# A change to a kernel

A Trainium2 kernel in raw Bass. Each change is traced through the code before it is run; then its result is given, and at the end why.

## The inputs

From the reference program:

~~~python
D_MODEL = 1024
BATCH = 1
SEQ = 512
DEPTH = 2
N_EVEN = (DEPTH + 1) // 2
N_ODD = DEPTH // 2
EPS = 1e-6
ROPE_THETA = 10000.0
NEG_INF = -1e30
TINY = 1e-30
FORCE_SCORE = 1e9
Q_BLOCK = 128
S5_WIDTH = D_MODEL // 2
S5_GROUP = 16
S5_GROUPS = S5_WIDTH // S5_GROUP
S5_STATE = 64
DT_MIN = 1e-3
DT_MAX = 1e-1
MLA_HEADS = 4
MLA_NOPE = 128
MLA_ROPE = 64
MLA_V = 128
MLA_WIDTH = MLA_HEADS * MLA_V
MLA_KV_RANK = D_MODEL // 4
MLA_Q_RANK = 3 * MLA_KV_RANK
EVEN_SPLITS = (S5_WIDTH, S5_WIDTH, MLA_Q_RANK, MLA_KV_RANK, MLA_ROPE, MLA_WIDTH)
EVEN_IN = sum(EVEN_SPLITS)
EVEN_MIX = S5_WIDTH + MLA_WIDTH
NSA_HEADS = 8
NSA_GROUPS = 2
NSA_REP = NSA_HEADS // NSA_GROUPS
NSA_DIM = 128
NSA_WIDTH = NSA_HEADS * NSA_DIM
NSA_KV = NSA_GROUPS * NSA_DIM
CMP_LEN = 32
CMP_STRIDE = 16
CMP_HIDDEN = 256
SEL_BLOCK = 64
SEL_TOP = 16
SEL_Q_CHUNK = 32
WINDOW = 512
ODD_SPLITS = (NSA_WIDTH, NSA_KV, NSA_KV, NSA_KV, NSA_KV, NSA_KV, NSA_KV, 3 * NSA_HEADS, NSA_WIDTH)
~~~

The reference program's inputs, by name, type and shape:

~~~text
x: float32 [1, 512, 1024]
c: float32 [1, 1024]
positions: int32 [1, 512]
pre_norm_g: float32 [2, 1024]
post_norm_g: float32 [2, 1024]
w_ada: float32 [2, 1024, 3072]
b_ada: float32 [2, 3072]
ev_w_in: float32 [1, 1024, 2624]
ev_lam_re: float32 [1, 32, 64]
ev_lam_im: float32 [1, 32, 64]
ev_log_dt: float32 [1, 32]
ev_b_re: float32 [1, 32, 64, 16]
ev_b_im: float32 [1, 32, 64, 16]
ev_c_re: float32 [1, 32, 16, 64]
ev_c_im: float32 [1, 32, 16, 64]
ev_d_skip: float32 [1, 32, 16]
ev_w_glu: float32 [1, 512, 512]
ev_b_glu: float32 [1, 512]
ev_q_norm_g: float32 [1, 768]
ev_kv_norm_g: float32 [1, 256]
ev_w_uq: float32 [1, 768, 768]
ev_w_ukv: float32 [1, 256, 1024]
ev_w_out: float32 [1, 1024, 1024]
od_w_in: float32 [1, 1024, 3608]
od_cmp_k_pe: float32 [1, 32, 128]
od_cmp_k_w1: float32 [1, 4096, 256]
od_cmp_k_w2: float32 [1, 256, 128]
od_cmp_v_pe: float32 [1, 32, 128]
od_cmp_v_w1: float32 [1, 4096, 256]
od_cmp_v_w2: float32 [1, 256, 128]
od_w_out: float32 [1, 1024, 1024]
~~~

## The kernel

This version passes the check below. Parts that the changes do not touch are left out, as marked.

~~~python
import concourse.bass as bass
from concourse import mybir
from contextlib import ExitStack
import math
import numpy as np
F32 = mybir.dt.float32
F32R = mybir.dt.float32r
I32 = mybir.dt.int32
ALU = mybir.AluOpType
ACT = mybir.ActivationFunctionType
AX = mybir.AxisListType
P = 128
S = 512
NT = S // P
D = 1024
KD = D // P
# ... lines 17 to 20 left out
NG, NH, NP_ = 32, 16, 64
L = 8
NC = S // L
TAPS = L + 1
# ... lines 25 to 28 left out
HN, GN, REP, DN = 8, 2, 4, 128
NW = HN * DN
OD_KC, OD_VC, OD_KS, OD_VS, OD_KW, OD_VW = (NW + i * GN * DN for i in range(6))
OD_GATE = NW + 6 * GN * DN
OD_Z = OD_GATE + 3 * HN
NSCALE = DN ** -0.5
CL, CS, CH = 32, 16, 256
# ... lines 36 to 41 stand in the diff
TWO_PI = 2 * math.pi
PI_A = 6.28125
# ... lines 44 to 50 stand in the diff
Kc_done Kc_act T_zero T_stored W1_ready G_ready
pj_done pj_act th_act z_pool u_stored u_back V_done z_dve zero_ready
Xs_ready Y_done Y_act y_stored y_back y_skip y_sq y_arg y_tanh y_gelu glu_done glu_act ya_ready
cq_msq cq_rstd cq_scaled cqT_done cqT_act q_done q_act kv_done kv_act rope_done
s_done s_max s_exp s_scaled pt_done pt_act pt_dve o_dve out_done out_sq out_msq out_rstd out_gpg gpg_done gpg_ready
out_res kc_ready hid_done hid_tanh hid_sq hid_arg hid_ready cmp_done cmp_act cmp_rope cs_done cs_sub cs_exp cs_scaled
cpt_done cpt_act gate_act gate_ready stored v_act rope1 hT_dve pv_done mrow_act mcol_done macc_done msum_done mod1_ready kz_ready hidT_done hidT_act gT_done pad_ready rot_ready r8_ready wo_used w1_used w_hi w_lo mix_hi mix_lo h_full h_hi h_lo gate_w""".split()
def build_trunk(nc, t):
    with ExitStack() as ctx:
        def sb(name, shape, dt=F32):
            return ctx.enter_context(nc.sbuf_tensor(name, shape, dt))
        sem = {n: ctx.enter_context(nc.semaphore(n)) for n in SEMS}
        bank = [ctx.enter_context(nc.psum_tensor(f"bank{i}", [P, 512], F32)) for i in range(8)]
        ident = sb("ident", [P, P])
# ... lines 65 to 69 left out
        rows = sb("rows", [P, P])
        perows = sb("perows", [2 * CL, DN])
        peT = sb("peT", [P, 2 * CL])
        col = sb("col", [P, V_N])
        cst = sb("cst", [P, 4])
        mod = sb("mod", [P, 2, 24])
        pre = sb("pre", [P, 2, KD])
        gcol = sb("gcol", [P, 2, KD])
        sc = sb("sc", [P, KD])
        sct = sb("sct", [P, KD])
        hbg = sb("hbg", [P, 4])
        st1 = sb("st1", [P, 64])
        smax, ssum, srec = sb("smax", [P, 4]), sb("ssum", [P, 4]), sb("srec", [P, 4])
        halfpi = sb("halfpi", [P, 1])
# ... lines 84 to 86 left out
        xr = sb("xr", [P, NT, D])
# ... lines 88 to 90 left out
        hT, hTr = sb_split("hT", [P, KD, S])
        ring, ringr = sb_split("ring", [P, RING, SLOT])
        wgate, wgater = sb_split("wgate", [P, KD, 3 * HN])
        wgate_hi = sb("wgate_hi", [P, KD, 3 * HN], F32R)
        l0s, l0sr = sb_split("l0s", [P, SLOT])
        wkpe = l0s[:, 0:KD * P].rearrange("p (k n) -> p k n", k=KD)
        tabM = l0s[:, KD * P:].rearrange("p (a n) -> p a n", a=2)
# ... lines 98 to 125 left out
        NPW = 2 * TAPS + 2 * L + 2 * L + 3
        small = at(oT, NPW + 18, NP_)
        iP, iF, iC, iX = 0, 2 * TAPS, 2 * TAPS + 2 * L, 2 * TAPS + 4 * L
        st = at(oH, NPW, NG)
# ... lines 130 to 147 left out
        cqt = xr
# ... lines 149 to 153 left out
        mixT = at(oGT, KD, S)
        Pm, PT = at(oD + 1024, 3, S), at(oH + 2048, 2, S)
        rtmp = at(oH + 3072, 2, S)
        ra, rk = at(oU + 2048, S), at(oU + 2560, S)
        posb = at(oU + 3072, S)
        posi = posb.bitcast(I32)
# ... lines 160 to 177 left out
        mix1 = at(25200, KD, S)
        xn1 = at(14336, NT, D)
        hlo1, hlo1r = mix1, at_r("hlo1_r", 25200, KD, S)
        mixr = [at_r("mix0_r", oGT, KD, S), hlo1r]
# ... lines 182 to 191 left out
        def ada(l, j0, j1):
            for j in range(j0, j1):
                use(("ada", l, j), [(slice(0, 256), cols(t["w_ada"][l], 0, KD, 256 * j, 256 * j + 256))], (KD, 256))
        def colchunks(key, w, c0, n, r0=0, nk=KD):
# ... lines 196 to 229 left out
        def loaded_count(n):
            return 16 * sum(npieces[m] for m in range(n % RING, n + 1, RING))
        def slot(key):
            n = order[key]
            nk, w = loads[n][2]
            return ring[:, n % RING, 0:nk * w].rearrange("p (k n) -> p k n", k=nk)
# ... lines 236 to 240 left out
        def lo(key):
            nk, w = loads[order[key]][2]
            return ringr[:, order[key] % RING, 0:nk * w].rearrange("p (k n) -> p k n", k=nk)
# ... lines 244 to 260 left out
        def w_ready(eng, key):
            eng.wait_ge(sem[f"w_loaded{order[key] % RING}"], loaded_count(order[key]))
        scr_u = nc.dram_tensor("scr_u", (NG, NH, L, NC), F32, kind="Internal").ap()
        scr_y = nc.dram_tensor("scr_y", (NG, NH, L, NC), F32, kind="Internal").ap()
# ... lines 265 to 269 left out
        dtc = st1[0:32, 60:61]
        xin = t["x"][0].rearrange("(i p) d -> p i d", p=P)
# ... lines 272 to 305 left out
            if kind in ("wout0", "wout1"):
                l = int(kind[-1])
                return ("wo_used", 3 * l + key[1] + 1) if key[1] < 3 else ("out_done", NT * (l + 1))
            if kind == "w1":
                return ("w1_used", 3 * key[1] + key[2] + 1) if key[2] < 3 else ("hid_done", key[1] + 1)
            return "pj_done", NJ0 + max(n for n, x in enumerate(PJ1) if x != ("gate",) and weights1(x) == key) + 1
# ... lines 312 to 324 stand in the diff
            for i in range(NT):
                sp.wait_ge(sem["out_res"], NT + i + 1)
                sp.dma_start(out[i], xr[:, i, :]).then_inc(sem["stored"], 16)
            sp.wait_ge(sem["stored"], 16 * NT)
        @block.gpsimd
        def _(pool):
            g = nc.gpsimd
            chain = [0]
            def link(ins):
                chain[0] += 1
                ins.then_inc(sem["pool_chain"], 1)
                pool.wait_ge(sem["pool_chain"], chain[0])
            link(g.memset(ident[:], 0.0))
            g.affine_select(out=ident[:], in_=ident[:], compare_op=ALU.not_equal, fill=1.0, base=0,
# ... lines 339 to 344 left out
            g.memset(ones[:], 1.0).then_inc(sem["masks_ready"], 1)
            g.memset(neghalf[:], -0.5).then_inc(sem["masks_ready"], 1)
            link(g.memset(cmaskb[:], 0.0))
            g.affine_select(out=cmaskb[:], in_=cmaskb[:], compare_op=ALU.is_ge, fill=NEG, base=0,
                            pattern=[[-1, P]], channel_multiplier=1).then_inc(sem["masks_ready"], 1)
            link(g.memset(cmpmask[:], 0.0))
            g.affine_select(out=cmpmask[:], in_=cmpmask[:], compare_op=ALU.is_ge, fill=NEG, base=-(CL - 1),
                            pattern=[[P, NT], [-CS, NCMP]], channel_multiplier=1).then_inc(sem["masks_ready"], 1)
            link(g.memset(valid[:], 1.0))
            g.affine_select(out=valid[:], in_=valid[:], compare_op=ALU.is_ge, fill=0.0, base=-(CL - 1),
                            pattern=[[P, NT]], channel_multiplier=1).then_inc(sem["masks_ready"], 1)
            pool.wait_ge(sem["ident_ready"], 2)
            g.tensor_copy(identb[:], ident[:]).then_inc(sem["masks_ready"], 1)
            pool.wait_ge(sem["masks_ready"], 2)
# ... lines 359 to 362 left out
            def residual(l):
                for i in range(NT):
# ... lines 365 to 367 left out
                    if l == 0 and i == 0:
                        pool.wait_ge(sem["x_loaded"], 32)
                    g.tensor_tensor(xr[:, i, :], xr[:, i, :], (otmp, otmp1)[l][:, i % 2, :], ALU.add).then_inc(sem["out_res"], 1)
# ... lines 371 to 379 left out
            def silu2(z, tanh, n, first, f0=0):
                for f in range(f0, f0 + n):
                    pool.wait_ge(sem["th_act"], first + f - f0 + 1)
                    link(g.tensor_scalar(tanh[:, f % 2, :], tanh[:, f % 2, :], 1.0, None, ALU.add))
# ... lines 384 to 393 left out
            residual(1)
        @block.scalar
        def _(act):
            a = nc.scalar
            chain = [0]
            def link(ins):
# ... lines 400 to 407 stand in the diff
                   (V_KVN, t["ev_kv_norm_g"].rearrange("l (k p) -> (l k) p", p=P)),
                   (V_BGLU, t["ev_b_glu"].rearrange("l (k p) -> (l k) p", p=P)),
                   (V_DSK, t["ev_d_skip"][0].rearrange("(k a) h -> k (a h)", k=4))]
            for r, src in vec:
# ... lines 412 to 420 stand in the diff
            act.dma_start(BA[64:128], t["ev_b_im"][0].rearrange("g p h -> p g h")).then_inc(sem["s5_loaded"], 16)
            act.dma_start(CN[:, :, 0:64], t["ev_c_re"][0].rearrange("(f a) h p -> (a h) f p", f=4)).then_inc(sem["s5_loaded"], 16)
            act.dma_start(CN[:, :, 64:128], t["ev_c_im"][0].rearrange("(f a) h p -> (a h) f p", f=4)).then_inc(sem["s5_loaded"], 16)
            for e in range(2):
                act.dma_start(wkpe[:, :, 64 * e:64 * e + 64], cols(ev_in, 0, KD, EV_KPE, EV_KPE + RO)).then_inc(sem["small_w_loaded"], 16)
# ... lines 426 to 440 stand in the diff
                        act.wait_ge(sem["x_loaded"], 16)
                    if l == 1:
                        act.wait_ge(sem["out_res"], i + 1)
                        act.wait_ge(sem["out_sq"], 2 * NT)
                        if i:
                            act.wait_ge(sem["ssq_done"], NT + i)
                    a.activation((hT[:, 2 * i:2 * i + 2, :] if l == 0 else sqj).rearrange("p k n -> p (k n)"), xr[:, i, :], ACT.Square, accum_out=ssx[:, i:i + 1]).then_inc(sem["ssq_done"], 1)
# ... lines 448 to 470 stand in the diff
                src = bank[2 + b][0:64, 0:32 * n].rearrange("p (a g) -> p a g", g=NG)
                a.copy(st[0:64, 16 * b:16 * b + n, :], src).then_inc(sem["st_act"], 1)
                a.copy(st[64:128, 16 * b:16 * b + n, :], src).then_inc(sem["st_act"], 1)
            act.wait_ge(sem["CT_done"], 1)
            c1 = C1.rearrange("p g h -> p (g h)")
            a.copy(c1[0:64, :], bank[6][0:64, :]).then_inc(sem["C_act"], 1)
            a.mul(c1[64:128, :], bank[6][64:128, :], -1.0).then_inc(sem["C_act"], 1)
            act.wait_ge(sem["BB_done"], 1)
# ... lines 479 to 485 stand in the diff
            def hT_tiles(l):
                act.wait_ge(sem["mod_ready"], 3 + 2 * l)
                for k in range(0, KD, 2):
                    act.wait_ge(sem["xT_done"], KD * l + k + 1)
                    a.activation((hT, hlo1)[l][:, k, :], bank[k % 4][:, :], ACT.Identity, bias=mod[:, l, k:k + 1],
                                 scale=pre[:, l, k:k + 1]).then_inc(sem["hT_act"], 1)
# ... lines 492 to 499 left out
            def z_tile(n, b, z, tanh, f, zn):
# ... lines 501 to 504 left out
                a.activation(tanh[:, zn % 2, :], b[:, :], ACT.Tanh, scale=0.5).then_inc(sem["th_act"], 1)
# ... lines 506 to 510 left out
            def K_blocks(hh):
                for b in range(4 * hh, 4 * hh + 4):
                    act.wait_ge(sem["Kc_done"], b + 1)
                    if b == 0:
                        act.wait_ge(sem["tab_cos"], 1)
                    if b == 4:
                        act.wait_ge(sem["T_stored"], 16 * L)
# ... lines 518 to 521 left out
                for s in range(L):
                    act.dma_start(TP[NH * s:NH * s + NH, 16 * hh:16 * hh + 16, NH * s:P],
                                  Kh[0:NH, :, 0:P - NH * s]).then_inc(sem["T_stored"], 16)
            for n, tile in enumerate(PJ0):
                if tile[0] == "u":
                    pj_wait(n)
                    f = tile[1]
                    a.copy(uTp[:, f, :].rearrange("p (s c) -> p c s", s=L),
                           bank[n % 4][:, :].rearrange("p (c s) -> p c s", s=L)).then_inc(sem["pj_act"], 1)
                    act.wait_ge(sem["pj_act"], n + 1)
                    act.dma_start(scr_u[8 * f:8 * f + 8].rearrange("g h s c -> (g h) (s c)"), uTp[:, f, :]).then_inc(sem["u_stored"], 16)
                elif tile[0] == "cq":
                    pj_wait(n)
                    if n == 4:
                        act.wait_ge(sem["xT_done"], KD)
# ... lines 537 to 543 left out
                elif tile[0] == "kpe":
# ... lines 545 to 548 left out
                    for s in range(L):
                        act.dma_start(U[NH * s:NH * s + NH, :, :], scr_u[:, :, s, :].rearrange("g h c -> h g c")).then_inc(sem["u_back"], 16)
                elif tile[0] == "za":
                    if tile[1] == 0:
                        act.wait_ge(sem["T_stored"], 32 * L)
                    z_tile(n, bank[n % 4], zaT, th, tile[1], tile[1])
                    if tile[1] == 3:
# ... lines 556 to 559 left out
                        for s in range(L):
                            act.dma_start(scr_y[:, :, s, :].rearrange("g h c -> h g c"), Yb[NH * s:NH * s + NH, :, :]).then_inc(sem["y_stored"], 16)
                        act.wait_ge(sem["y_stored"], 16 * L)
# ... lines 563 to 565 left out
            for f in range(8):
                act.wait_ge(sem["cqT_done"], f + 1)
                dst = cqT[:, f, :] if f < 6 else ckvT[:, f - 6, :]
                a.activation(dst, bank[4 + f % 4][:, :], ACT.Copy, scale=col[:, V_QN + f:V_QN + f + 1]).then_inc(sem["cqT_act"], 1)
# ... lines 570 to 572 left out
            a.activation(y2.rearrange("p f n -> p (f n)"), y2.rearrange("p f n -> p (f n)"), ACT.Tanh, scale=C_GELU).then_inc(sem["y_tanh"], 1)
# ... lines 574 to 581 left out
            for f in range(4):
                act.wait_ge(sem["glu_done"], f + 1)
                a.activation(y2[:, f, :], bank[f][:, :], ACT.Tanh, scale=0.25, bias=hbg[:, f:f + 1]).then_inc(sem["glu_act"], 1)
# ... lines 585 to 590 left out
            def attend(l, units, n0, Pb, PTb, nP, mix):
                N, per = len(units), len(units) // (MH, HN)[l]
                for n in range(N + 6):
# ... lines 594 to 597 left out
                    if n < N:
# ... lines 599 to 603 left out
                        a.activation(Pb[:, n % nP, 0:w], bank[SB[n % 3]][:, 0:w], ACT.Exp, bias=smax[:, n % 4:n % 4 + 1],
# ... lines 605 to 632 left out
            act.dma_start(th1[:, 0, :].bitcast(I32), t["positions"].to_broadcast([P, S])).then_inc(sem["pos_loaded"], 16)
# ... lines 634 to 636 left out
            sines(1, tabN[:, 1, :], tabN[:, 0, :], cst[:, 2:3], rt1[:, 0, :], rt1[:, 1, :])
            n0 = NJ0
            def hidden():
# ... lines 640 to 647 left out
                for b in range(2):
                    act.wait_ge(sem["hid_arg"], b + 1)
                    a.activation(hsq[b][0:NB], hsq[b][0:NB], ACT.Tanh, scale=C_GELU).then_inc(sem["hid_tanh"], 1)
            for n, tile in enumerate(PJ1):
# ... lines 652 to 656 left out
                if tile == ("z", 4):
# ... lines 658 to 663 left out
                    a.mul(vc[0:NCMP].rearrange("p g n -> p (g n)"), bank[5][0:NCMP, 0:GN * DN], 0.5).then_inc(sem["cmp_act"], 1)
                if tile == ("z", 6):
                    for g in range(GN):
                        act.wait_ge(sem["cs_sub"], g + 1)
                        pc = Pc[g].rearrange("p a n -> p (a n)")
                        a.activation(pc, pc, ACT.Exp).then_inc(sem["cs_exp"], 1)
# ... lines 670 to 673 left out
                elif kind == "gate":
                    a.activation(gT[0:3 * HN], b[0:3 * HN, :], ACT.Tanh, scale=0.5).then_inc(sem["gate_act"], 1)
# ... lines 676 to 686 left out
        @block.vector
        def _(dve):
            v = nc.vector
            chain = [0]
            def link(ins):
                chain[0] += 1
# ... lines 693 to 699 stand in the diff
            for r in (iF, iC):
                v.memset(small[0:32, r, :], 1.0).then_inc(sem["dve_chain"], 1)
            chain[0] += 6
            def reduce_angle(k, r, ang, absr):
                link(v.tensor_scalar(k, ang, 1.0 / TWO_PI, MAGIC, ALU.mult, ALU.add))
                link(v.tensor_scalar(k, k, MAGIC, None, ALU.subtract))
                link(v.scalar_tensor_tensor(r, k, -PI_A, ang, ALU.mult, ALU.add))
                link(v.scalar_tensor_tensor(r, k, -PI_B, r, ALU.mult, ALU.add))
# ... lines 708 to 729 stand in the diff
                    v.tensor_scalar(msx[:, i:i + 1], ssx[:, i:i + 1], 1.0 / D, EPS, ALU.mult, ALU.add).then_inc(sem["msq_done"], 1)
            def normalise(l, dst):
# ... lines 732 to 739 stand in the diff
                v.tensor_tensor(T0, a_re, b_re, ALU.mult).then_inc(sem["dve_chain"], 1)
                v.tensor_tensor(T1, a_im, b_im, ALU.mult).then_inc(sem["dve_chain"], 1)
                v.tensor_tensor(T2, a_re, b_im, ALU.mult).then_inc(sem["dve_chain"], 1)
                chain[0] += 3
                link(v.tensor_tensor(T3, a_im, b_re, ALU.mult))
                v.tensor_tensor(o_re, T0, T1, ALU.subtract).then_inc(sem["dve_chain"], 1)
                chain[0] += 1
                ins = v.tensor_tensor(o_im, T2, T3, ALU.add)
# ... lines 748 to 751 left out
            def sm(a0, n):
                return small[0:32, a0:a0 + n, :]
            def one(a0, n):
                return small[0:32, a0:a0 + 1, :].to_broadcast([32, n, NP_])
            dve.wait_ge(sem["lam_exp"], 3)
            dve.wait_ge(sem["lam_sin"], 2)
            v.tensor_tensor(sm(iP + 1, 1), sm(NPW + 9, 1), sm(NPW + 8, 1), ALU.mult).then_inc(sem["dve_chain"], 1)
            chain[0] += 1
            link(v.tensor_tensor(sm(iP + TAPS + 1, 1), sm(NPW + 9, 1), sm(NPW + 7, 1), ALU.mult))
            link(v.tensor_tensor(X(10), X(0), X(0), ALU.mult))
            link(v.tensor_tensor(X(11), X(1), X(1), ALU.mult))
            link(v.tensor_tensor(X(10), X(10), X(11), ALU.add))
            link(v.reciprocal(X(10), X(10)))
            link(v.tensor_scalar(X(11), small[0:32, iP + 1, :], 1.0, None, ALU.subtract))
            ni = small[0:32, iP + TAPS + 1, :]
            link(v.tensor_tensor(X(12), X(11), X(0), ALU.mult))
            link(v.tensor_tensor(X(13), ni, X(1), ALU.mult))
            link(v.tensor_tensor(X(12), X(12), X(13), ALU.add))
            link(v.tensor_tensor(small[0:32, iX, :], X(12), X(10), ALU.mult))
            link(v.tensor_tensor(X(12), ni, X(0), ALU.mult))
            link(v.tensor_tensor(X(13), X(11), X(1), ALU.mult))
            link(v.tensor_tensor(X(12), X(12), X(13), ALU.subtract))
            link(v.tensor_tensor(small[0:32, iX + 1, :], X(12), X(10), ALU.mult))
# ... lines 775 to 778 left out
            cmul(sm(NPW + 14, 1), sm(NPW + 15, 1), sm(NPW + 8, 1), sm(NPW + 7, 1), sm(NPW + 8, 1), sm(NPW + 7, 1), 1)
            w_re, w_im = NPW + 14, NPW + 15
            def square():
                cmul(sm(w_re, 1), sm(w_im, 1), sm(w_re, 1), sm(w_im, 1), sm(w_re, 1), sm(w_im, 1), 1)
            square()
            square()
            for base in (iF, iC):
                p, q = base, base + L
                for n in (1, 2, 4):
                    end = base == iC and n == 4
# ... lines 789 to 794 stand in the diff
            def modulation0():
                dve.wait_ge(sem["mcol_done"], 6)
                v.tensor_tensor(mod[:, 0, :], bank[1][:, 0:24], col[:, V_BADA:V_BADA + 24], ALU.add).then_inc(sem["mod_ready"], 1)
                dve.wait_ge(sem["mod_ready"], 1)
                scales(0)
            def modulation1_sums(j0, j1):
                for j in range(j0, j1):
                    key = ("ada", 1, j)
                    w_ready(dve, key)
                    link(v.tensor_scalar(macc[j], slot(key)[:, 0, :], sc[:, 0:1], None, ALU.mult))
                    for k in range(1, KD):
                        ins = v.scalar_tensor_tensor(macc[j], slot(key)[:, k, :], sc[:, k:k + 1], macc[j], ALU.mult, ALU.add)
                        if k < KD - 1:
                            link(ins)
                    ins.then_inc(sem["macc_done"], 1)
            def modulation1(d0):
                for d in range(d0, d0 + 3):
                    dve.wait_ge(sem["msum_done"], d + 1)
                    v.tensor_tensor(mod[:, 1, 4 * d:4 * d + 4], bank[MB[d // 3][d % 3]][:, 0:512:P], col[:, V_BADA + 24 + 4 * d:V_BADA + 28 + 4 * d], ALU.add).then_inc(sem["mod1_ready"], 1)
# ... lines 814 to 817 left out
            def hT_tiles(l):
                dve.wait_ge(sem["mod_ready"], 3 + 2 * l)
                for k in range(1, KD, 2):
                    dve.wait_ge(sem["xT_done"], KD * l + k + 1)
                    v.tensor_scalar((hT, hlo1)[l][:, k, :], bank[k % 4][:, :], pre[:, l, k:k + 1], mod[:, l, k:k + 1], ALU.mult, ALU.add).then_inc(sem["hT_dve"], 1)
# ... lines 823 to 831 left out
            fr = st[:, iX, :].unsqueeze(2).to_broadcast([P, NG, NH])
            fi = st[:, iX + 1, :].unsqueeze(2).to_broadcast([P, NG, NH])
# ... lines 834 to 836 left out
            link(v.tensor_tensor(Bb, Bb, tb, ALU.add))
# ... lines 838 to 848 left out
            for qq in range(4):
                if qq >= 2:
                    dve.wait_ge(sem["GT_done"], 2 * (qq - 1))
                G4 = Gc[qq % 2].rearrange("p g (s h) -> p g s h", s=L)
                T4 = tmpG[:, :, 0:L * NH].rearrange("p g (s h) -> p g s h", s=L)
                link(v.tensor_tensor(G4, powers(iP, L, qq, True), per_tap(Bb, L, qq), ALU.mult))
                link(v.tensor_tensor(T4, powers(iP + TAPS, L, qq, True), per_tap(iBb, L, qq), ALU.mult))
                v.tensor_tensor(G4, G4, T4, ALU.add).then_inc(sem["G_ready"], 1)
            dve.wait_ge(sem["C_act"], 3)
            for qq in range(4):
# ... lines 859 to 863 left out
                v.tensor_tensor(W4, W4, T4, ALU.add).then_inc(sem["W1_ready"], 1)
            for qq in range(2):
                gs = slice(16 * qq, 16 * qq + 16)
                def co(base):
                    return st[:, base:base + L, gs].rearrange("p a g -> p g a").unsqueeze(3).to_broadcast([P, 16, L, L])
                def fi_(base):
                    return st[:, base:base + L, gs].rearrange("p b g -> p g b").unsqueeze(2).to_broadcast([P, 16, L, L])
                c4 = rotc[:, gs, :].rearrange("p g (a b) -> p g a b", a=L)
                s4 = rots[:, gs, :].rearrange("p g (a b) -> p g a b", a=L)
                t4 = at(oD + 2048, 16, L, L)
                link(v.tensor_tensor(c4, co(iC), fi_(iF), ALU.mult))
                link(v.tensor_tensor(t4, co(iC + L), fi_(iF + L), ALU.mult))
                link(v.tensor_tensor(c4, c4, t4, ALU.subtract))
                link(v.tensor_tensor(s4, co(iC), fi_(iF + L), ALU.mult))
                link(v.tensor_tensor(t4, co(iC + L), fi_(iF), ALU.mult))
                link(v.tensor_tensor(s4, s4, t4, ALU.add))
            v.tensor_scalar(rots[0:64], rots[0:64], -1.0, None, ALU.mult).then_inc(sem["rot_ready"], 1)
            dve.wait_ge(sem["GT_done"], 8)
            link(v.tensor_copy(r8b, st[:, iX + 2, :].unsqueeze(2).to_broadcast([P, NG, NC])))
# ... lines 883 to 887 left out
            link(v.tensor_tensor(msq_c[:, 0:4], ssq_c[:, 0:4], ssq_c[:, 4:8], ALU.add))
            link(v.tensor_tensor(msq_c[:, 0:4], msq_c[:, 0:4], ssq_c[:, 8:12], ALU.add))
            link(v.tensor_scalar(msq_c[:, 4:8], ssq_c[:, 12:16], 1.0 / KVR, EPS, ALU.mult, ALU.add))
            v.tensor_scalar(msq_c[:, 0:4], msq_c[:, 0:4], 1.0 / QR, EPS, ALU.mult, ALU.add).then_inc(sem["cq_msq"], 1)
            for hh in range(2):
# ... lines 893 to 906 left out
                link(v.tensor_tensor(zv, zv, tv, ALU.add))
                link(v.tensor_tensor_scan(tv, r8b[:, 16 * hh:16 * hh + 16, :].rearrange("p g c -> p (g c)"), zv, 0.0, ALU.mult, ALU.add))
# ... lines 909 to 917 left out
            for f in range(4):
                v.scalar_tensor_tensor(yT[:, f, :], uTp[:, f, :], col[:, V_DSK + f:V_DSK + f + 1], yT[:, f, :], ALU.mult, ALU.add).then_inc(sem["y_skip"], 1)
            dve.wait_ge(sem["y_sq"], 1)
            yv, sv = yT.rearrange("p f n -> p (f n)"), y2.rearrange("p f n -> p (f n)")
            link(v.tensor_scalar(sv, sv, 0.044715, 1.0, ALU.mult, ALU.add))
            v.tensor_tensor(sv, sv, yv, ALU.mult).then_inc(sem["y_arg"], 1)
            dve.wait_ge(sem["y_tanh"], 1)
            v.scalar_tensor_tensor(yv, sv, 1.0, yv, ALU.add, ALU.mult).then_inc(sem["y_gelu"], 1)
            dve.wait_ge(sem["y_gelu"], 1)
            def rope(dst, x, cos, sin, q, tmp, scalar=1.0):
# ... lines 928 to 933 left out
                return v.tensor_tensor(dst, A, B, ALU.add)
            dve.wait_ge(sem["tab_cos"], 1)
            rt = (rtmp[:, 0, :], rtmp[:, 1, :])
            rope(kpT, kpT, tabM[:, 0, :], tabM[:, 1, :], 32, rt).then_inc(sem["rope_done"], 1)
# ... lines 938 to 942 left out
            for j in range(2):
                dve.wait_ge(sem["q_done"], 3 * j + 3)
                dve.wait_ge(sem["rope_done"], j + 1)
                rope(qpT[:, j, :], bank[(3 * j + 2) % 4][:, :], tabM[:, 0, :], tabM[:, 1, :], 32, rt).then_inc(sem["rope_done"], 1)
# ... lines 947 to 952 left out
            for f in range(4):
                dve.wait_ge(sem["glu_act"], f + 1)
                link(v.scalar_tensor_tensor(y2[:, f, :], y2[:, f, :], 1.0, yT[:, f, :], ALU.add, ALU.mult))
                v.scalar_tensor_tensor(mixT[:, f, :].rearrange("p (c s) -> p s c", s=L), y2[:, f, :].rearrange("p (s c) -> p s c", s=L),
                                       0.125, zaT[:, f, :].rearrange("p (c s) -> p s c", s=L), ALU.mult, ALU.mult).then_inc(sem["ya_ready"], 1)
# ... lines 958 to 960 left out
            def attend(l, units, n0, Pb, PTb, nP, heads, mix, z, gated):
                N, per = len(units), len(units) // heads
                f0 = (4, 0)[l]
                for n in range(N + 6):
# ... lines 965 to 968 left out
                    if n < N:
                        w = P * (units[n][1] + 1)
                        dve.wait_ge(sem["s_done"], n0 + n + 1)
                        v.reduce_max(smax[:, n % 4:n % 4 + 1], bank[SB[n % 3]][:, 0:w], AX.X, negate=True).then_inc(sem["s_max"], 1)
# ... lines 973 to 1002 left out
            def output(l, tmp):
                for i in range(NT):
                    dve.wait_ge(sem["out_sq"], 2 * (NT * l + i + 1))
                    link(v.tensor_tensor(mso[:, i:i + 1], sso[:, 2 * i:2 * i + 1], sso[:, 2 * i + 1:2 * i + 2], ALU.add))
                    v.tensor_scalar(mso[:, i:i + 1], mso[:, i:i + 1], 1.0 / D, EPS, ALU.mult, ALU.add).then_inc(sem["out_msq"], 1)
# ... lines 1008 to 1014 left out
            mean_squares(1)
            normalise(1, xn1)
# ... lines 1017 to 1020 left out
            dve.wait_ge(sem["pos_loaded"], 32)
            ang = th1[:, 0, :]
            link(v.tensor_copy(rt1[:, 1, :], ang.bitcast(I32)))
            link(v.tensor_scalar(ang, rt1[:, 1, :], cst[:, 0:1], None, ALU.mult))
            reduce_angle(rt1[:, 1, :], rt1[:, 0, :], ang, rt1[:, 1, :]).then_inc(sem["tab_abs"], 1)
            dve.wait_ge(sem["tab_cos"], 2)
# ... lines 1027 to 1029 left out
            for n, tile in enumerate(PJ1):
# ... lines 1031 to 1035 left out
                if kind == "cmp":
                    kv, gg = tile[1:]
                    for e in range(2):
                        ins = v.tensor_tensor(R[kv][:, CS * e:CS * e + CS, gg, :],
                                              b[:, CS * e:CS * e + CS * NCMP].rearrange("p (n l) -> p l n", l=CS),
                                              peT[:, CL * kv + CS * e:CL * kv + CS * e + CS].unsqueeze(2).to_broadcast([P, CS, NCMP]), ALU.add)
# ... lines 1042 to 1049 left out
            v.tensor_scalar(gates.rearrange("p i n -> p (i n)"), bank[6][:, 0:NT * 3 * HN], 0.5, 0.5, ALU.mult, ALU.add).then_inc(sem["gate_ready"], 1)
            split_low(dve, v, ("z", 0))
            for b in range(2):
                dve.wait_ge(sem["hid_sq"], 2 * (b + 1))
                hv, qv = hid[b][0:NB], hsq[b][0:NB]
                link(v.tensor_scalar(qv, qv, 0.044715, 1.0, ALU.mult, ALU.add))
                v.tensor_tensor(qv, qv, hv, ALU.mult).then_inc(sem["hid_arg"], 1)
            for b in range(2):
                hv, qv = hid[b][0:NB], hsq[b][0:NB]
                dve.wait_ge(sem["hid_tanh"], b + 1)
                v.scalar_tensor_tensor(hv, qv, 1.0, hv, ALU.add, ALU.mult).then_inc(sem["hid_ready"], 1)
# ... lines 1061 to 1069 left out
            for b in range(GN):
# ... lines 1071 to 1073 left out
                link(v.tensor_tensor(pc4, bank[6 + b][:, 0:496].rearrange("p (r i n) -> p r i n", r=REP, i=NT),
                                     cmpmask[:].unsqueeze(1).to_broadcast([P, REP, NT, NCMP]), ALU.add))
                link(v.reduce_max(ng, Pc[b], AX.X, negate=True))
                v.tensor_tensor(Pc[b], Pc[b], ng.unsqueeze(2).to_broadcast([P, 16, NCMP]), ALU.add).then_inc(sem["cs_sub"], 1)
                dve.wait_ge(sem["cs_exp"], b + 1)
                link(v.reduce_sum(sm_, Pc[b], AX.X))
# ... lines 1080 to 1088 left out
            attend(1, U1, N0, Pm1, PT1, 3, HN, mix1, zT, True)
            mix_low(1, 7, mix1)
            for j in range(2, 4):
                split_low(dve, v, ("wout1", j))
            output(1, otmp1)
        @block.tensor
# ... lines 1095 to 1103 stand in the diff
                for j in (2 * d, 2 * d + 1):
                    key = ("ada", 0, j)
                    w_ready(pe, key)
                    for k in range(KD):
                        ins = m.matmul(bank[7 * (d % 2)][0:1, 256 * (j % 2):256 * (j % 2) + 256], sc[:, k:k + 1], slot(key)[:, k, :],
                                       start=k == 0, stop=k == KD - 1)
                    ins.then_inc(sem["mod_done"], 1)
            def mod_cols(d):
                pe.wait_ge(sem["mrow_act"], d + 1)
                for f in range(4):
# ... lines 1114 to 1131 stand in the diff
            pe.wait_ge(sem["st_act"], 4)
# ... lines 1133 to 1139 stand in the diff
            def gate_rows(l):
                pe.wait_ge(sem["mod_ready"], 3 + 2 * l)
                if l == 0:
                    pe.wait_ge(sem["C_act"], 3)
                else:
                    pe.wait_ge(sem["out_gpg"], NT)
                for k in range(KD):
                    ins = m.matmul(bank[6 + k // 4][:, P * (k % 4):P * (k % 4) + P], gcol[:, l, k:k + 1].to_broadcast([P, P]), ident[:], start=True, stop=True)
                    if k % 4 == 3:
                        ins.then_inc(sem["gpg_done"], 1)
            def x_transposes(l, src):
                for k in range(KD):
# ... lines 1152 to 1162 left out
                    for i in range(NT):
                        if k == 0:
                            pe.wait_ge(sem["xn_ready"], NT * l + i + 1)
                        ins = m.transpose(bank[k % 4][:, P * i:P * i + P], src[:, i, P * k:P * k + P], ident[:])
# ... lines 1167 to 1171 left out
            x_transposes(0, xr)
            h_ready(0)
            def f_tile(b, w, c0, rhs=hT, nk=KD):
# ... lines 1175 to 1177 left out
            def t_tile(b, w, i, n):
                for k in range(KD):
                    ins = m.matmul(b, hT[:, k, P * i:P * i + P], w[:, k, 0:n], start=k == 0, stop=k == KD - 1)
                return ins
            def s5_transposes(b0):
                for b in range(b0, b0 + 4):
# ... lines 1184 to 1190 left out
                    for g in range(4):
                        ins = m.transpose(bank[4 + b % 4][:, P * g:P * g + P], Gc[(b // 2) % 2][:, 4 * (b % 2) + g, :], ident[:])
                    ins.then_inc(sem["GT_done"], 1)
            def s5_kernels(b0):
                for b in range(b0, b0 + 4):
# ... lines 1196 to 1199 left out
                    for g in range(4):
                        ins = m.matmul(bank[4 + b % 4][0:NH, P * g:P * g + P], Bb[:, 4 * b + g, :], W1[:, 4 * b + g, 0:L * NH], start=True, stop=True)
                    ins.then_inc(sem["Kc_done"], 1)
            def s5_states():
                pe.wait_ge(sem["u_back"], 16 * L)
# ... lines 1205 to 1210 left out
            def s5_outputs():
                pe.wait_ge(sem["T_stored"], 32 * L)
# ... lines 1213 to 1257 left out
            for f in range(8):
                if f >= 4:
                    pe.wait_ge(sem["cqT_act"], f - 3)
                for i in range(NT):
                    ins = m.transpose(bank[4 + f % 4][:, P * i:P * i + P], cqt[:, i, P * f:P * f + P], ident[:])
# ... lines 1263 to 1296 left out
            def attend(units, n0, scores, Pb, PTb, heads, h0, values, extra):
# ... lines 1298 to 1300 left out
                for n in range(N + 3):
# ... lines 1302 to 1310 left out
                    if 0 <= u < N:
# ... lines 1312 to 1314 left out
                        for j in range(units[u][1] + 1):
                            ins = m.transpose(bank[TB[u % 2]][:, P * j:P * j + P], Pb[:, u % 3, P * j:P * j + P], ident[:])
# ... lines 1317 to 1326 left out
                            extra(dst, h, i)
                            first = False
                        last_b = extra is None or b == 1
                        for j in range(i + 1):
                            ins = m.matmul(dst, values(h, b, j), PTb[:, u % 2, P * j:P * j + P], start=first and j == 0, stop=last_b and j == i)
                        ins.then_inc(sem["pv_done"], 1)
# ... lines 1333 to 1339 stand in the diff
            pe.wait_ge(sem["kz_ready"], 3)
            pe.wait_ge(sem["glu_act"], 4)
            mod_sums(3, MB[1])
            pe.wait_ge(sem["mod1_ready"], 6)
            attend(U0, 0, scores0, Pm, PT, MH, 0, lambda h, b, j: vM[:, j, P * h:P * h + P], None)
            def three(dst, ah, al, bh, bl, start, stop):
# ... lines 1346 to 1348 left out
            def output(l):
                for j in range(4):
                    key = (f"wout{l}", j)
                    pe.wait_ge(sem["w_lo"], sorder[key] + 1)
                    for ks in ([range(KD - 1), range(KD - 1, KD)] if j == 0 else [range(KD)]):
# ... lines 1354 to 1357 left out
                        for i in range(NT):
                            for k in ks:
                                ts = slice(P * i, P * i + P)
                                ins = three(bank[2 * i + j // 2][:, 256 * (j % 2):256 * (j % 2) + 256], hTr[:, k, ts], mixr[l][:, k, ts],
                                            hi(key)[:, k, :], lo(key)[:, k, :], k == 0, k == KD - 1)
# ... lines 1363 to 1398 left out
            def compressed():
                pe.wait_ge(sem["small_w_loaded"], 80)
                for b in range(2):
                    pe.wait_ge(sem["hid_ready"], b + 1)
                    for e in range(2):
                        ins = m.transpose(bank[6 + b][:, 64 * e:64 * e + NB], hid[b][0:NB, e, :], ident[0:NB, 0:NB])
# ... lines 1405 to 1423 left out
            for n, tile in enumerate(PJ1):
                if tile == ("z", 0):
                    hidden()
                    pe.wait_ge(sem["gate_act"], 1)
                    for i in range(NT):
                        ins = m.transpose(bank[6][:, 24 * i:24 * i + 24], gT[0:24, P * i:P * i + P], ident[0:24, 0:24])
# ... lines 1430 to 1442 left out
                for k in range(KD):
                    if n == 0:
                        pe.wait_ge(sem["h_lo"], k + 1)
                    first, last = k == 0, k == KD - 1
# ... lines 1447 to 1456 left out
            for h in range(HN):
# ... lines 1458 to 1461 left out
                for i in range(NT):
                    ins = m.transpose(bank[h % 2][0:NCMP, P * i:P * i + P], Pc[h // REP][:, NT * (h % REP) + i, :], ident[:])
# ... lines 1464 to 1473 left out
_INS = ['x', 'c', 'positions', 'pre_norm_g', 'post_norm_g', 'w_ada', 'b_ada', 'ev_w_in', 'ev_lam_re', 'ev_lam_im', 'ev_log_dt',
# ... lines 1475 to 1484 left out
def kernel(**inputs):
# ... lines 1486 to 1496 left out
    t["cst"] = nc.dram_tensor("in_cst", (P, 4), F32, kind="ExternalInput").ap()
# ... lines 1498 to 1501 left out
~~~

## The check

Each version is built for the chip and then run in the instruction-level simulator with its race detector on. The run must end, and the outputs must be finite and agree with the reference within bounds. A version can fail by a data race, a semaphore race, a deadlock, NaN or inf, wrong values, a read of memory that it has not written, or a refusal by the build. The simulator fills memory that was never written with NaN and refuses most reads of bytes that still belong to an earlier tile.

## Change 1, to the kernel above

~~~diff
--- before.py
+++ after.py
@@ -36,6 +36,7 @@
 NCMP = (S - CL) // CS + 1
 SLOT = 2048
 RING = 4
+R0 = 4
 C_GELU = math.sqrt(2.0 / math.pi)
 PI_SAFE = 3.1415925
 MAGIC = 12582912.0
@@ -44,7 +45,7 @@
 PI_B = float(np.float32(TWO_PI - 6.28125))
 PI_C = TWO_PI - PI_A - PI_B
 V_C, V_PRE, V_BADA, V_POST, V_QN, V_KVN, V_BGLU, V_DSK, V_N = 0, 8, 24, 72, 88, 94, 96, 100, 104
-SEMS = """w_loaded0 w_loaded1 w_loaded2 w_loaded3 vec_loaded const_loaded pos_loaded x_loaded lam_loaded
+SEMS = """c_loaded half_ready col_done out_half w_loaded0 w_loaded1 w_loaded2 w_loaded3 vec_loaded const_loaded pos_loaded x_loaded lam_loaded
 s5_loaded small_w_loaded ident_ready masks_ready pool_chain dve_chain act_chain colT_done col_ready sc_ready
 mod_done mod_ready ssq_done msq_done rstd_ready xn_ready xT_done hT_act tab_abs tab_sin tab_cos
 lam_exp lam_red lam_sin pw_ready stT_done st_act CT_done C_act BB_done B_ready GT_done GT_act
@@ -312,13 +313,18 @@
         block = ctx.enter_context(nc.Block())
         @block.sync
         def _(sp):
-            sp.dma_start(xr[:], xin).then_inc(sem["x_loaded"], 16)
+            sp.dma_start(rows[V_C:V_C + KD, :], t["c"].rearrange("o (k p) -> (o k) p", p=P)).then_inc(sem["c_loaded"], 16)
+            sp.dma_start(small[0:32, NPW, :], t["ev_lam_re"][0]).then_inc(sem["lam_loaded"], 16)
+            sp.dma_start(small[0:32, NPW + 1, :], t["ev_lam_im"][0]).then_inc(sem["lam_loaded"], 16)
+            sp.dma_start(dtc, t["ev_log_dt"].rearrange("o g -> g o")).then_inc(sem["lam_loaded"], 16)
             for n, (key, pieces, (nk, w)) in enumerate(loads):
                 if n >= RING:
                     name, count = last_use(loads[n - RING][0])
                     sp.wait_ge(sem[name], count)
                 for where, src in pieces:
                     sp.dma_start(slot(key)[:, :, where], src).then_inc(sem[f"w_loaded{n % RING}"], 16)
+                if n == RING - 1:
+                    sp.dma_start(xr[:], xin).then_inc(sem["x_loaded"], 16)
                 if key == ("wout0", 3):
                     sp.wait_ge(sem["cqT_done"], 8)
                     sp.dma_start(xr[:], xin).then_inc(sem["x_loaded"], 16)
@@ -400,8 +406,19 @@
                 chain[0] += 1
                 ins.then_inc(sem["act_chain"], 1)
                 act.wait_ge(sem["act_chain"], chain[0])
-            vec = [(V_C, t["c"].rearrange("o (k p) -> (o k) p", p=P)),
-                   (V_PRE, t["pre_norm_g"].rearrange("l (k p) -> (l k) p", p=P)),
+            X = lambda n: small[0:32, NPW + n, :]
+            act.wait_ge(sem["colT_done"], 1)
+            a.activation(sct[:], bank[0][:, 0:KD], ACT.Tanh, scale=0.5).then_inc(sem["sc_ready"], 1)
+            act.wait_ge(sem["lam_loaded"], 48)
+            a.activation(dtc, dtc, ACT.Exp).then_inc(sem["lam_exp"], 1)
+            act.wait_ge(sem["lam_red"], 1)
+            a.activation(X(9), X(2), ACT.Exp).then_inc(sem["lam_exp"], 1)
+            a.activation(small[0:32, iX + 2, :], X(2), ACT.Exp, scale=float(L)).then_inc(sem["lam_exp"], 1)
+            act.wait_ge(sem["half_ready"], 1)
+            act.wait_ge(sem["lam_red"], 2)
+            a.activation(X(7), X(5), ACT.Sin).then_inc(sem["lam_sin"], 1)
+            a.activation(X(8), X(6), ACT.Sin, scale=-1.0, bias=halfpi[0:32, :]).then_inc(sem["lam_sin"], 1)
+            vec = [(V_PRE, t["pre_norm_g"].rearrange("l (k p) -> (l k) p", p=P)),
                    (V_BADA, t["b_ada"].rearrange("l (k p) -> (l k) p", p=P)),
                    (V_POST, t["post_norm_g"].rearrange("l (k p) -> (l k) p", p=P)),
                    (V_QN, t["ev_q_norm_g"].rearrange("l (k p) -> (l k) p", p=P)),
@@ -412,9 +429,6 @@
                 act.dma_start(rows[r:r + src.shape[0], :], src).then_inc(sem["vec_loaded"], 16)
             for b in range(2):
                 act.dma_start(perows[CL * b:CL * b + CL, :], t[("od_cmp_k_pe", "od_cmp_v_pe")[b]][0]).then_inc(sem["vec_loaded"], 16)
-            act.dma_start(small[0:32, NPW, :], t["ev_lam_re"][0]).then_inc(sem["lam_loaded"], 16)
-            act.dma_start(small[0:32, NPW + 1, :], t["ev_lam_im"][0]).then_inc(sem["lam_loaded"], 16)
-            act.dma_start(dtc, t["ev_log_dt"].rearrange("o g -> g o")).then_inc(sem["lam_loaded"], 16)
             act.dma_start(cst[:], t["cst"]).then_inc(sem["const_loaded"], 16)
             act.dma_start(posi, t["positions"].to_broadcast([P, S])).then_inc(sem["pos_loaded"], 16)
             act.dma_start(BA[0:64], t["ev_b_re"][0].rearrange("g p h -> p g h")).then_inc(sem["s5_loaded"], 16)
@@ -426,15 +440,6 @@
             act.dma_start(wgate[:], cols(od_in, 0, KD, OD_GATE, OD_GATE + 3 * HN)).then_inc(sem["small_w_loaded"], 16)
             for b in range(2):
                 act.dma_start(w2[:, b], cols(t[("od_cmp_k_w2", "od_cmp_v_w2")[b]][0], 0, 2, 0, DN)).then_inc(sem["small_w_loaded"], 16)
-            X = lambda n: small[0:32, NPW + n, :]
-            act.wait_ge(sem["lam_loaded"], 48)
-            a.activation(dtc, dtc, ACT.Exp).then_inc(sem["lam_exp"], 1)
-            act.wait_ge(sem["lam_red"], 1)
-            a.activation(X(9), X(2), ACT.Exp).then_inc(sem["lam_exp"], 1)
-            a.activation(small[0:32, iX + 2, :], X(2), ACT.Exp, scale=float(L)).then_inc(sem["lam_exp"], 1)
-            act.wait_ge(sem["col_ready"], 1)
-            a.activation(sct[:], col[:, V_C:V_C + KD], ACT.Tanh, scale=0.5).then_inc(sem["sc_ready"], 1)
-            a.mul(hbg[:], col[:, V_BGLU:V_BGLU + 4], 0.5)
             def squares(l):
                 for i in range(NT):
                     if l == 0 and i == 0:
@@ -448,23 +453,17 @@
             def sines(n, sin_out, cos_out, sgn, r_ap, abs_ap):
                 act.wait_ge(sem["tab_abs"], n + 1)
                 a.activation(sin_out, r_ap, ACT.Sin, scale=sgn).then_inc(sem["tab_sin"], 1)
-                a.activation(cos_out, abs_ap, ACT.Sin, scale=-1.0, bias=cst_half_pi()).then_inc(sem["tab_cos"], 1)
-            def cst_half_pi(rows_=P):
-                return halfpi[0:rows_, :]
+                a.activation(cos_out, abs_ap, ACT.Sin, scale=-1.0, bias=halfpi[:]).then_inc(sem["tab_cos"], 1)
+            act.wait_ge(sem["const_loaded"], 16)
+            sines(0, tabM[:, 1, :], tabM[:, 0, :], cst[:, 3:4], ra, rk)
             squares(0)
-            act.wait_ge(sem["const_loaded"], 16)
-            act.wait_ge(sem["masks_ready"], 7)
-            act.wait_ge(sem["lam_red"], 2)
-            a.activation(X(7), X(5), ACT.Sin).then_inc(sem["lam_sin"], 1)
-            a.activation(X(8), X(6), ACT.Sin, scale=-1.0, bias=cst_half_pi(32)).then_inc(sem["lam_sin"], 1)
-            sines(0, tabM[:, 1, :], tabM[:, 0, :], cst[:, 3:4], ra, rk)
             def mod_rows(d0, d1):
                 for d in range(d0, d1):
                     act.wait_ge(sem["mod_done"], 2 * d + 2)
                     if d >= 2:
                         act.wait_ge(sem["mcol_done"], d - 1)
                     a.copy(mrow[0:1, d % 2, :], bank[7 * (d % 2)][0:1, :]).then_inc(sem["mrow_act"], 1)
-            mod_rows(0, 3)
+            mod_rows(0, R0)
             for b in range(4):
                 n = min(16, NPW - 16 * b)
                 act.wait_ge(sem["stT_done"], b + 1)
@@ -479,7 +478,9 @@
             a.copy(BB.rearrange("p g h -> p (g h)"), bank[2][:, :]).then_inc(sem["B_ready"], 1)
             act.wait_ge(sem["CT_done"], 2)
             a.mul(C2.rearrange("p g h -> p (g h)"), bank[3][:, :], -1.0).then_inc(sem["C_act"], 1)
-            mod_rows(3, 6)
+            act.wait_ge(sem["col_ready"], 1)
+            a.mul(hbg[:], col[:, V_BGLU:V_BGLU + 4], 0.5)
+            mod_rows(R0, 6)
             for j in range(2):
                 act.wait_ge(sem["gpg_done"], j + 1)
                 a.copy(gpg[:, 512 * j:512 * j + 512], bank[6 + j][:, :]).then_inc(sem["gpg_ready"], 1)
@@ -693,7 +694,7 @@
                 ins.then_inc(sem["dve_chain"], 1)
                 dve.wait_ge(sem["dve_chain"], chain[0])
             X = lambda n: small[0:32, NPW + n, :]
-            v.memset(halfpi[:], math.pi / 2).then_inc(sem["masks_ready"], 1)
+            v.memset(halfpi[:], math.pi / 2).then_inc(sem["half_ready"], 1)
             v.memset(small[0:32, iP, :], 1.0).then_inc(sem["dve_chain"], 1)
             for r in (iP + TAPS, iF + L, iC + L):
                 v.memset(small[0:32, r, :], 0.0).then_inc(sem["dve_chain"], 1)
@@ -708,22 +709,13 @@
                 link(v.scalar_tensor_tensor(r, k, -PI_C, r, ALU.mult, ALU.add))
                 link(v.tensor_scalar(r, r, PI_SAFE, -PI_SAFE, ALU.min, ALU.max))
                 return v.scalar_tensor_tensor(absr, r, -1.0, r, ALU.mult, ALU.max)
+            dve.wait_ge(sem["sc_ready"], 1)
+            link(v.scalar_tensor_tensor(sc[:], sct[:], 1.0, bank[0][:, 0:KD], ALU.add, ALU.mult))
+            v.tensor_scalar(sc[:], sc[:], 0.5, None, ALU.mult).then_inc(sem["sc_ready"], 1)
             dve.wait_ge(sem["lam_exp"], 1)
             v.tensor_scalar(X(2), X(0), dtc, None, ALU.mult).then_inc(sem["lam_red"], 1)
             link(v.tensor_scalar(X(3), X(1), dtc, None, ALU.mult))
             reduce_angle(X(4), X(5), X(3), X(6)).then_inc(sem["lam_red"], 1)
-            dve.wait_ge(sem["colT_done"], 2)
-            v.tensor_copy(col[:], bank[0][:, 0:V_N]).then_inc(sem["col_ready"], 1)
-            v.tensor_copy(peT[:], bank[0][:, 128:192]).then_inc(sem["col_ready"], 1)
-            dve.wait_ge(sem["pos_loaded"], 16)
-            dve.wait_ge(sem["const_loaded"], 16)
-            link(v.tensor_copy(rk, posi))
-            link(v.tensor_scalar(posb, rk, cst[:, 1:2], None, ALU.mult))
-            reduce_angle(rk, ra, posb, rk).then_inc(sem["tab_abs"], 1)
-            dve.wait_ge(sem["sc_ready"], 1)
-            dve.wait_ge(sem["col_ready"], 2)
-            link(v.scalar_tensor_tensor(sc[:], sct[:], 1.0, col[:, V_C:V_C + KD], ALU.add, ALU.mult))
-            v.tensor_scalar(sc[:], sc[:], 0.5, None, ALU.mult).then_inc(sem["sc_ready"], 1)
             def mean_squares(l):
                 for i in range(NT):
                     dve.wait_ge(sem["ssq_done"], NT * l + i + 1)
@@ -732,8 +724,6 @@
                 for i in range(NT):
                     dve.wait_ge(sem["rstd_ready"], NT * l + i + 1)
                     v.tensor_scalar(dst[:, i, :], xr[:, i, :], rsx[:, i:i + 1], None, ALU.mult).then_inc(sem["xn_ready"], 1)
-            mean_squares(0)
-            normalise(0, xr)
             tt = [at(oD + 2048 + 256 * q, 4, NP_) for q in range(4)]
             def cmul(o_re, o_im, a_re, a_im, b_re, b_im, n, last=False):
                 T0, T1, T2, T3 = (q[0:32, 0:n, :] for q in tt)
@@ -789,6 +779,17 @@
                     cmul(sm(p + n, n), sm(q + n, n), sm(p, n), sm(q, n), one(w_re, n), one(w_im, n), n, last=end)
                     if not end:
                         square()
+            dve.wait_ge(sem["colT_done"], 3)
+            v.tensor_copy(col[:], bank[6][:, 0:V_N]).then_inc(sem["col_ready"], 1)
+            v.tensor_copy(peT[:], bank[6][:, 128:192]).then_inc(sem["col_ready"], 1)
+            dve.wait_ge(sem["col_ready"], 2)
+            dve.wait_ge(sem["pos_loaded"], 16)
+            dve.wait_ge(sem["const_loaded"], 16)
+            link(v.tensor_copy(rk, posi))
+            link(v.tensor_scalar(posb, rk, cst[:, 1:2], None, ALU.mult))
+            reduce_angle(rk, ra, posb, rk).then_inc(sem["tab_abs"], 1)
+            mean_squares(0)
+            normalise(0, xr)
             def scales(l):
                 v.scalar_tensor_tensor(pre[:, l, :], mod[:, l, KD:2 * KD], 1.0, col[:, V_PRE + KD * l:V_PRE + KD * l + KD], ALU.add, ALU.mult).then_inc(sem["mod_ready"], 1)
                 v.tensor_tensor(gcol[:, l, :], mod[:, l, 2 * KD:], col[:, V_POST + KD * l:V_POST + KD * l + KD], ALU.mult).then_inc(sem["mod_ready"], 1)
@@ -1095,9 +1096,8 @@
         def _(pe):
             m = nc.tensor
             pe.wait_ge(sem["ident_ready"], 2)
-            pe.wait_ge(sem["vec_loaded"], 160)
-            m.transpose(bank[0][:, 0:V_N], rows[0:V_N, :], ident[0:V_N, 0:V_N]).then_inc(sem["colT_done"], 1)
-            m.transpose(bank[0][:, 128:192], perows[:, :], ident[0:64, 0:64]).then_inc(sem["colT_done"], 1)
+            pe.wait_ge(sem["c_loaded"], 16)
+            m.transpose(bank[0][:, 0:KD], rows[0:KD, :], ident[0:KD, 0:KD]).then_inc(sem["colT_done"], 1)
             def mod_row(d):
                 if d >= 2:
                     pe.wait_ge(sem["mrow_act"], d - 1)
@@ -1114,18 +1114,21 @@
                     ins = m.transpose(bank[1][:, 4 * d + f:4 * d + f + 1], mrow[0:1, d % 2, P * f:P * f + P], ident[0:1, 0:1])
                 ins.then_inc(sem["mcol_done"], 1)
             pe.wait_ge(sem["sc_ready"], 2)
-            pe.wait_ge(sem["col_ready"], 2)
             mod_row(0)
-            mod_row(1)
-            mod_cols(0)
-            mod_row(2)
-            mod_cols(1)
+            for d in range(1, R0):
+                mod_row(d)
+                mod_cols(d - 1)
+                if d == 1:
+                    pe.wait_ge(sem["vec_loaded"], 144)
+                    m.transpose(bank[6][:, 0:V_N], rows[0:V_N, :], ident[0:V_N, 0:V_N]).then_inc(sem["colT_done"], 1)
+                    m.transpose(bank[6][:, 128:192], perows[:, :], ident[0:64, 0:64]).then_inc(sem["colT_done"], 1)
             pe.wait_ge(sem["pw_ready"], 1)
             for j in range(NPW):
                 ins = m.transpose(bank[2 + j // 16][0:64, 32 * (j % 16):32 * (j % 16) + 32], small[0:32, j, :], ident[0:32, 0:32])
                 if j % 16 == 15 or j == NPW - 1:
                     ins.then_inc(sem["stT_done"], 1)
             pe.wait_ge(sem["s5_loaded"], 64)
+            pe.wait_ge(sem["col_ready"], 2)
             for f in range(4):
                 ins = m.transpose(bank[6][:, P * f:P * f + P], CN[:, f, :], ident[:])
             ins.then_inc(sem["CT_done"], 1)
@@ -1133,7 +1136,7 @@
             m.matmul(bank[2][:, :], swap[:], BA.rearrange("p g h -> p (g h)"), start=True, stop=True).then_inc(sem["BB_done"], 1)
             pe.wait_ge(sem["C_act"], 2)
             m.matmul(bank[3][:, :], swap[:], C1.rearrange("p g h -> p (g h)"), start=True, stop=True).then_inc(sem["CT_done"], 1)
-            for d in range(3, 6):
+            for d in range(R0, 6):
                 mod_row(d)
                 mod_cols(d - 1)
             mod_cols(5)
@@ -1333,7 +1336,7 @@
             def scores0(dst, h, i, b, w):
                 m.matmul(dst[:, 0:w], qnT[:, h, P * i:P * i + P], knT[:, h, 0:w], start=True, stop=False)
                 m.matmul(dst[:, 0:w], qpT[:, h // 2, P * i:P * i + P], (kpT, kz)[h % 2][:, 0:w], start=False, stop=False)
-            pe.wait_ge(sem["masks_ready"], 7)
+            pe.wait_ge(sem["masks_ready"], 6)
             pe.wait_ge(sem["q_act"], 4)
             pe.wait_ge(sem["kv_act"], 8)
             pe.wait_ge(sem["rope_done"], 3)
~~~

### Trace

1. Hunks in order.
   - Constants: `R0 = 4`. `SEMS` gains `c_loaded`, `half_ready`, `col_done`, `out_half`.
   - SP queue: new first DMAs for c into `rows[0:8]`, two lambda rows into `small`, and `dtc`. `xr` is loaded after ring load n = 3.
   - ACT start: tanh of `bank[0][:, 0:KD]`, the lambda Exp and Sin work, then the `vec` DMAs (c removed).
   - ACT: lambda DMAs and the old lambda/`sct`/`hbg` block removed.
   - ACT: `sines(0, ...)` now precedes `squares(0)`, and the `masks_ready` 7 wait goes. `mod_rows(0, R0)`.
   - ACT later: `hbg` after `col_ready`, then `mod_rows(R0, 6)`.
   - DVE: `halfpi` signals `half_ready`. `sc` is computed early from `bank[0]`. The column copies, the position angles, `mean_squares(0)` and `normalise(0, xr)` move behind the power tables.
   - PE: c transposed alone into bank 0. The other vectors go to bank 6 inside the `mod_row` loop at d == 1. `col_ready` wait moved. Remaining rows run `range(R0, 6)`. `masks_ready` 7 becomes 6.

2. Semaphore total. Counting the `SEMS` names line by line gives about 144 with the four new ones. The Trainium skill's overview page gives 256 hardware semaphores on the core, of which some are reserved, so space is likely not an issue. `col_done` and `out_half` have no printed use and are harmless.

3. Counts on `vec_loaded`. The list now holds PRE, BADA, POST, QN, KVN, BGLU and DSK, which is 7, plus 2 for `perows`. 9 × 16 = 144, matching `pe.wait_ge(sem["vec_loaded"], 144)`. Rows 0 to 7 come from SP under `c_loaded`, on which PE waits 16 first. All 104 rows are written before the second transpose reads them.

4. `masks_ready`. The Pool increments printed are ones, neghalf, cmaskb, cmpmask, valid and identb: 6. The seventh was `halfpi`, now `half_ready`, on which ACT waits before its Sin with `bias=halfpi[0:32, :]`. The printed wait of 6 is met.

5. Bank 0 at the start. PE writes `bank[0][:, 0:KD]` and raises `colT_done` to 1. ACT waits 1, reads it and raises `sc_ready` to 1. DVE waits 1, reads bank 0 with `sct` (one PSUM operand only, legal), links, and its second op raises `sc_ready` to 2. PE waits 2 before `mod_row(0)` overwrites bank 0. ACT's read ended before `sc_ready` 1 and DVE's before the link. No race.

6. Lambda handshake. ACT waits `lam_loaded` 48 (three SP DMAs), Exp on `dtc`, `lam_exp` 1. DVE waits 1, writes X(2), `lam_red` 1. ACT does its two Exps (`lam_exp` 3). DVE finishes the angle, `lam_red` 2. ACT does its two Sins, `lam_sin` 2. Later DVE waits of `lam_exp` 3 and `lam_sin` 2 are met. The DVE chain opens with 6 memset increments and `chain[0] += 6`, so the first link, now in the `sc` block, waits for 7. This closes.

7. ACT's order after that: the DMAs are issued, then `act.wait_ge(sem["const_loaded"], 16)`, then `sines(0, tabM[:, 1, :], ...)`, then `squares(0)`, then `mod_rows(0, R0)`. The first wait inside `sines` with n = 0 is `act.wait_ge(sem["tab_abs"], n + 1)`, that is 1. Who raises `tab_abs`? The line `reduce_angle(rk, ra, posb, rk).then_inc(sem["tab_abs"], 1)` on DVE; the other printed one, in `rt1`, belongs to layer 1 and stands far later on the same DVE stream.

8. DVE's order. After `sc`, the lambda angles and the power tables it meets `dve.wait_ge(sem["colT_done"], 3)`. The `posi` copy and the `tab_abs` increment both stand after that wait at the same level. So `tab_abs` reaches 1 only once `colT_done` is 3.

9. PE's order. `colT_done` is 1 from the c transpose. Then `mod_row(0)`. In the loop with d = 1: `mod_row(1)`, `mod_cols(0)`, and only afterwards the `if d == 1` block with the two transposes into bank 6 that raise `colT_done` to 2 and 3. `mod_row(0)` and `mod_row(1)` need only `sc_ready` and ring loads 0 to 3, issued by SP without a wait. `mod_cols(0)` opens with `pe.wait_ge(sem["mrow_act"], d + 1)`, that is 1.

10. Who raises `mrow_act`? The copy in `mod_rows`: `a.copy(mrow[0:1, d % 2, :], ...).then_inc(sem["mrow_act"], 1)`, on ACT. Its first call is `mod_rows(0, R0)`, behind `sines(0, ...)`. Does any earlier ACT instruction raise it? None printed does.
    - PE at `mod_cols(0)` waits for ACT (`mrow_act` 1).
    - ACT in `sines(0, ...)` waits for DVE (`tab_abs` 1).
    - DVE waits for PE (`colT_done` 3).
    
    Each engine runs its own instruction stream and synchronises through semaphores, as the Trainium skill's overview of the architecture states, so a wait at the head of a stream holds the increments behind it. This is a cycle.

11. Does the old order show that the cycle is new? There both transposes preceded all `mod_row` work, so `colT_done` 2 never depended on `mrow_act`. Moving the angle block behind the column copies and the copies behind `mod_cols(0)` made the dependency. The angle block itself needs only `posi` and `cst`, yet it sits behind the wait.

12. Remaining places, briefly. The R0 = 4 split: ACT d = 3 wants `mod_done` 8 and `mcol_done` 2, and PE issues `mod_row(3)` after `mod_cols(1)`; `mod_cols(3)` falls in the later loop at d = 4. The split itself is consistent. Bank 6 is read into `col` and `peT` before PE waits `col_ready` 2 and writes CN there. `x_loaded` still gets 16 then 32.

13. Ranking. The three-engine cycle is reached on every schedule, before any of layer 0's projections, and no race or bad operand was found ahead of it. The forecast is that PE, ACT and DVE stop on `mrow_act`, `tab_abs` and `colT_done`, and the run never ends.

Verdict before the run: it deadlocks (chance of passing: 2 in 100).

### Result

The version deadlocked.

~~~text
DeadlockException: Deadlock detected!
simulate(): machine quiescent with 43 timeline(s) still parked — deadlock:
  core 0 I-1568: parked on SemWait { wait: SyncWait { sync_type: semaphore, id: 120, ant_name: Some("colT_done"), wait_mode: sem_ge_imm, wait_value: Some(3), wait_reg: None }, receive_overhead_ns: 7 }
  core 0 I-254: parked on SemWait { wait: SyncWait { sync_type: semaphore, id: 126, ant_name: Some("msq_done"), wait_mode: sem_ge_imm, wait_value: Some(1), wait_reg: None }, receive_overhead_ns: 35 }
[cut]
~~~

## Trying a fix

Step 10 found this cycle. I-1568, parked on colT_done at 3, is its DVE link; I-254, msq_done at 1, likely Pool's, waits behind it. The repair puts both bank 6 transposes before mod_cols(0), where nothing they need depends on mrow_act.

~~~diff
--- before.py
+++ after.py
@@ -1118,9 +1118,9 @@
             for d in range(1, R0):
                 mod_row(d)
-                mod_cols(d - 1)
                 if d == 1:
                     pe.wait_ge(sem["vec_loaded"], 144)
                     m.transpose(bank[6][:, 0:V_N], rows[0:V_N, :], ident[0:V_N, 0:V_N]).then_inc(sem["colT_done"], 1)
                     m.transpose(bank[6][:, 128:192], perows[:, :], ident[0:64, 0:64]).then_inc(sem["colT_done"], 1)
+                mod_cols(d - 1)
             pe.wait_ge(sem["pw_ready"], 1)
             for j in range(NPW):
~~~

PE reaches colT_done 3 needing only sc_ready 2, four ring loads and vec_loaded 144, whose DMAs ACT issues before sines. DVE then raises tab_abs, and ACT reaches mod_rows. Bank 6 is apart from banks 0, 7 and 1. The mrow_act and mcol_done counts stay. Hidden buffer overlaps in left-out lines, exposed by the moved angle block, remain the main risk. Chance of passing: 85 in 100.

The patched version passed the check.

The run confirms that both deadlock waits clear and the outputs agree; the patched version was not run on a chip. The patch cures the ring. In program order, `mod_cols(0)` now stands behind the wait for `vec_loaded` at 144 and the two transposes. "Four ring loads" and "likely Pool's" rest on left-out lines. No other printed place needs mending.

## Why change 1 failed

An engine's stream does not pass an unmet wait, so an increment that stands behind a wait must not be needed, through any chain of engines, to meet that wait.

Before the change, both column transposes stood ahead of all `mod_row` and `mod_cols` work, so nothing that VectorE needed from them depended on ScalarE's row copies.

A chip would hang as well (not run): the Trainium skill's page on debugging hangs names an unsatisfiable set of semaphore waits as a cause.

The trace in hindsight. The forecast of a deadlock was right. Steps 7 to 10 decided it. Step 11 is partly false: in the old code the angle block already stood behind the column copies and their wait on `colT_done` at 2, and `sines(0, ...)` already stood before `mod_rows`. What made the dependency is the move of the two transposes behind `mod_cols(0)` on the tensor engine.

Recounted: 144 semaphore names, 9 × 16 = 144 on `vec_loaded`, six printed `masks_ready` increments, six memset increments before the first VectorE link, and `mod_done` 8 with `mcol_done` 2 for d = 3.

The first result shows the wait of step 8 directly. The ScalarE and tensor waits are not in the printed part of the message; the patched version, which moves nothing but `mod_cols(d - 1)` behind the transposes, supports them by passing. It also supports the `R0` split of step 12 in the simulator. Step 9's claim about ring loads 0 to 3 rests partly on left-out lines that fix the load order. No second fault showed.

To carry over. When a change moves a producer behind another wait on its engine, follow that wait to the instruction that raises it, then each wait in front of that instruction in turn, and check that no chain returns to the starting engine behind its own unmet wait.
